# A change to a kernel

A Trainium2 kernel in raw Bass. Each change is traced through the code before it is run; then its result is given, and at the end why.

## The inputs

From the reference program:

~~~python
D_MODEL = 1024
BATCH = 1
SEQ = 1024
DEPTH = 1
N_MIXERS = 2
N_A_LAYERS = (DEPTH + N_MIXERS - 1) // N_MIXERS
N_B_LAYERS = DEPTH // N_MIXERS
A_HEADS = D_MODEL // 128
A_HEAD_DIM = 128
A_V_DIM = 128
Q_RANK = 256
KV_RANK = 256
IDX_HEADS = 8
IDX_DIM = 64
TOPK_MAX = 256
Q_BLOCK = 128
A_IN = Q_RANK + KV_RANK + IDX_DIM + IDX_HEADS
NUM_BUCKETS = 32
MAX_DISTANCE = 128
G_HEADS = 4
G_KD = D_MODEL // 2
G_VD = D_MODEL
G_DK = G_KD // G_HEADS
G_DV = G_VD // G_HEADS
G_RANK = 16
GATE_TAU = 16.0
CHUNK = 64
B_IN = 2 * G_KD + 2 * G_VD + G_RANK
D_FF = 2816
CONV_WIDTH = 3
EPS = 1e-6
N_META = 16
HEAD_DIM = 64
ATTN_HEADS = (D_MODEL // 2) // HEAD_DIM
KV_HEADS = 2
GQA_GROUP = ATTN_HEADS // KV_HEADS
ATTN_WIDTH = ATTN_HEADS * HEAD_DIM
KV_WIDTH = KV_HEADS * HEAD_DIM
LRU_WIDTH = D_MODEL // 2
LRU_BLOCKS = 8
LRU_BLOCK = LRU_WIDTH // LRU_BLOCKS
LRU_C = 8.0
CONV_WIDTH_2 = 4
WINDOW = 128
BLOCK = 128
PAD = BLOCK - N_META
MIX_WIDTH = ATTN_WIDTH + LRU_WIDTH
NEG = -1e30
def setup_inputs(seed=0):
    out = dict(first_inputs(seed))
    for name, value in second_inputs(seed + 1).items():
        if name != "x":
            out[name + "_2"] = value
    return out
def setup_inputs(seed=0):
    import zlib
    import numpy as np
    out = dict(_drawn_inputs(seed))
    spreads = {}
    factors = {'rel_bias': 3.861,
     'a_g_cq': 3.954,
     'g_mix': 2.908,
     'f_conv_b': 4.479,
     'b_a_2': 45.091,
     'b_x_2': 22.216,
     'attn_sinks_2': 8.0}
    for name, (base, spread) in spreads.items():
        noise = np.random.default_rng([zlib.crc32(name.encode()), seed]).standard_normal(out[name].shape)
        drawn = base * np.exp(spread * noise) if base else spread * noise
        out[name] = __import__('jax').numpy.asarray(drawn.astype(out[name].dtype))
    for name, factor in factors.items():
        out[name] = (out[name] * factor).astype(out[name].dtype)
    return out
~~~

## The kernel

This version passes the check below. Parts that the changes do not touch are left out, as marked.

~~~python
from contextlib import ExitStack
from math import ceil, log
import numpy as np
import concourse.bass as bass
from concourse import mybir
P = 128
F32 = mybir.dt.float32
F32R = mybir.dt.float32r
I32 = mybir.dt.int32
ALU = mybir.AluOpType
ACT = mybir.ActivationFunctionType
AX = mybir.AxisListType
# ... lines 13 to 41 left out
    def sb(self, stack, name, shape, dt=F32):
        self.n += 1
        return stack.enter_context(self.nc.sbuf_tensor(f"{name}_{self.n}", shape, dt))
    def sb_right(self, stack, name, shape, dt=F32):
# ... lines 46 to 115 left out
def select_keys(c, d, score, mask):
# ... lines 117 to 130 left out
    with ExitStack() as st:
# ... lines 132 to 134 left out
        names = ("count", "goal", "took", "step", "step_up", "pos", "neg", "sgn", "up", "down", "final", "above", "keep",
# ... lines 136 to 146 left out
        with nc.Block() as block:
# ... lines 148 to 154 left out
            def _(act):
                def count(i):
                    act.wait_ge(cand_s, i + 1)
                    for qt in ON_ACT:
                        nc.scalar.activation(at(junk, qt), at(score, qt), ACT.Sign, bias=one(cand[i % 2], qt),
                                             scale=1.0, accum_out=one(s["count"], qt)).then_inc(act_count, 1)
# ... lines 161 to 172 left out
                for i in range(LAST):
                    count(i)
# ... lines 175 to 183 left out
            def _(dve):
                def count(i):
                    dve.wait_ge(cand_s, i + 1)
                    for qt in on_dve:
                        nc.vector.tensor_scalar(at(junk, qt), at(score, qt), one(cand[i % 2], qt), None, ALU.is_ge,
                                                ALU.add, accum_out=one(s["count"], qt)).then_inc(dve_count, 1)
                def choose(i):
                    dve.wait_ge(dve_count, n_dve * (i + 1))
                    dve.wait_ge(act_count, n_act * (i + 1))
                    nc.vector.tensor_tensor(s["took"][:, :], s["count"][:, :], s["goal"][:, :], ALU.is_ge)\
# ... lines 194 to 223 left out
                dve.sem_inc(cand_s, 1)
                for i in range(LAST):
                    count(i)
# ... lines 227 to 240 left out
                for qt in ON_ACT:
                    op = nc.vector.tensor_scalar(at(junk, qt), at(score, qt), one(s["above"], qt), None, ALU.is_ge,
                                                 ALU.add, accum_out=one(s["count"], qt))
                op.then_inc(above_s, 1)
                dve.wait_ge(above_s, 1)
                nc.vector.tensor_scalar(s["took"][:, negated], s["count"][:, negated], float(TOPK), None, ALU.is_ge)\
# ... lines 247 to 263 left out
            def _(pool):
# ... lines 265 to 271 left out
                def next_pair(i):
                    then(nc.gpsimd.tensor_tensor(raised[i % 2][:, :], cand[i % 2][:, :], s["up"][:, :], ALU.mult))
                    then(nc.gpsimd.tensor_tensor(cand[(i + 1) % 2][:, :], cand[i % 2][:, :], s["down"][:, :], ALU.mult))
                    pool.sem_inc(next_s, 1)
# ... lines 276 to 281 left out
                pool.sem_inc(next_s, 1)
# ... lines 283 to 305 left out
                for i in range(FIRST_BIT, LAST):
# ... lines 307 to 316 left out
                    pool.sem_inc(next_s, 1)
# ... lines 318 to 346 left out
def front(c, d, work, first, idx):
# ... lines 348 to 392 left out
    A, B, C, S = pair
# ... lines 394 to 423 left out
    with st, nc.Block() as block:
# ... lines 425 to 490 left out
        def _(pe):
            def total(of, src, to, need, count):
                pe.wait_ge(need, count)
# ... lines 494 to 699 left out
        def _(dve):
# ... lines 701 to 718 left out
            def shift_kv_weights():
# ... lines 720 to 729 left out
                dve.sem_inc(shifted_s, 1)
# ... lines 731 to 832 left out
                        query(h + 1)
                        if h == 0:
                            dve.wait_ge(spread_s, 3)
                            dve.wait_ge(tkv_s, 2)
                            norm(tkv[0], 0, 3, A, ckv_n)
                            norm(tkv[1], 1, 4, A, ckv_n)
                    if h == 0 and 3 <= i < 5:
                        dve.wait_ge(ckv_hi_s, i - 2)
                        dve.wait_ge(ckv_n, i - 2)
                        low(tkv[i - 3], i - 3, "g_ckv", ckv_hi, ckv_lo, ckv_lo_s)
            dve.wait_ge(ckv_lo_s, 2)
    return cq_hi, cq_lo, ckv_hi, ckv_lo, mask, window, score
def attention(c, d, cq_hi, cq_lo, ckv_hi, ckv_lo, mask, window, o, wo_raw):
    nc = c.nc
    SCALE = HD ** -0.5
    EARLY = 6
    ROUNDS, TILES, AHEAD = HEADS // 2, 2 * QT, 2
    NEAR, PROBS, PT, HALVES = 4, 4, 2, 2
    with ExitStack() as st:
        raw = c.sb(st, "wh_raw", [P, 6 * P])
        w_hi = c.sb(st, "wh_hi", [P, 4 * P], F32R)
        w_lo = c.sb(st, "wh_lo", [P, 4 * P], F32R)
        w_v = c.sb(st, "wh_v", [P, 2 * P])
        ckv = c.sb(st, "ckv", [P, 2, T])
        proj_hi = [c.sb(st, f"proj_hi{b}", [P, 2, T], F32R) for b in range(2)]
        proj_lo = [c.sb(st, f"proj_lo{b}", [P, 2, T], F32R) for b in range(2)]
        proj_v = [c.sb(st, f"proj_v{b}", [P, T]) for b in range(2)]
        near = [c.sb(st, f"near{i}", [P, 2 * P]) for i in range(NEAR)]
        prob = [c.sb(st, f"prob{i}", [P, T]) for i in range(PROBS)]
        pt = [c.sb(st, f"pt{i}", [P, T]) for i in range(PT)]
        top_far, top, neg_top, total, inv = (c.sb(st, n, [P, QT]) for n in ("top_far", "top", "neg_top", "total", "inv"))
        ring = [c.ps(st, f"ring{i}", [P, 2, 512]) for i in range(2)]
        turned = c.ps(st, "turned", [P, T])
        out = [c.ps(st, f"head_out{i}", [P, 512]) for i in range(HALVES)]
        wo_loaded, w_loaded, w_hi_s, w_lo_s, full, free, proj_hi_s = (c.sem(n) for n in (
            "wo_first_loaded", "wh_loaded", "wh_hi", "wh_lo", "ring_full", "ring_free", "proj_hi_done"))
        near_s, far_top_s, neg_s, exp_s, inv_s, prob_s, turned_s, pt_s, pv_s, out_s, ckv_s = (
            c.sem(n) for n in ("near_done", "far_top_done", "neg_top_done", "exp_done", "inv_done",
                               "prob_done", "turned_done", "pt_done", "pv_done", "out_copied", "ckv_summed"))
        order = [(0, "proj", n) for n in range(3)]
        for hh in range(2):
            for qt in range(QT):
                if hh == 0 and qt == EARLY:
                    order += [(1, "proj", n) for n in range(3)]
                order.append((hh, "logits", qt))
        place = {use: u for u, use in enumerate(order)}
        PER = len(order)
        def tile(i, hh, qt):
            return i * (2 * QT) + (QT * hh + qt)
        def parts(qt):
            return max(0, (qt - 1) * P), (P if qt == 0 else 0)
        def rounds(eng, body):
            with eng.Fori(0, ROUNDS - 1) as i:
                body(i, False)
            body(ROUNDS - 1, True)
        def ahead(i, m, last, project, logits):
            if m >= TILES:
                if last:
                    return
                i, m = i + 1, m - TILES
            if m in (0, EARLY):
                project(i, int(m == EARLY))
            logits(i, m // QT, m % QT)
        with nc.Block() as block:
            @block.sync
            def _(sp):
                sp.dma_start(raw[:, :], d["w_heads"][0]).then_inc(w_loaded, 16)
                with sp.Fori(1, HEADS) as h:
                    sp.wait_ge(w_lo_s, h)
                    sp.dma_start(raw[:, :], d["w_heads"][h]).then_inc(w_loaded, 16)
                for n in range(2):
                    sp.dma_start(wo_raw[n][:, :], d["a_w_o"][n]).then_inc(wo_loaded, 16)
                sp.wait_ge(wo_loaded, 32)
            @block.gpsimd
            def _(pool):
                def weights(i, hh):
                    pool.wait_ge(w_hi_s, i * 2 + (hh + 1))
                    nc.gpsimd.tensor_tensor(w_lo[:, :], raw[:, 0:4 * P], f32(w_hi[:, :]), ALU.subtract)\
                        .then_inc(w_lo_s, 1)
                count = pool.alloc_register("near_count")
# ... lines 913 to 920 stand in the diff
                                            mask[:, mask_at(qt) + before:mask_at(qt + 1)], ALU.subtract)\
                        .then_inc(near_s, 1)
                def body(i, last):
                    for m in range(TILES):
                        if m == 2:
                            weights(i, 1)
                        if m == 10 and not last:
                            weights(i + 1, 0)
                        near_part(i, m // QT, m % QT)
                for k in range(2):
                    nc.gpsimd.tensor_tensor(ckv[:, k, :], f32(ckv_hi[:, k, :]), f32(ckv_lo[:, k, :]), ALU.add)\
                        .then_inc(ckv_s, 1)
                weights(0, 0)
                rounds(pool, body)
            @block.tensor
            def _(pe):
                def project(i, hh):
                    for n in range(3):
                        project_one(i, hh, n)
                def project_one(i, hh, n):
                    u = place[hh, "proj", n]
                    if n == 0:
                        pe.wait_ge(w_lo_s, i * 2 + (hh + 1))
                    pe.wait_ge(free, i * PER + (u + 1))
                    if n == 2:
                        for j in range(QT):
                            for k in range(2):
                                mm = nc.tensor.matmul(ring[u % 2][:, j // 4, (j % 4) * P:(j % 4 + 1) * P],
                                                      ckv[:, k, j * P:(j + 1) * P], w_v[:, k * P:(k + 1) * P],
                                                      start=(k == 0), stop=(k == 1))
                        mm.then_inc(full, 1)
                        return
                    x_hi, x_lo = (cq_hi, cq_lo) if n == 0 else (ckv_hi, ckv_lo)
                    for j in range(2):
                        for k in range(2):
                            ks = slice((2 * n + k) * P, (2 * n + k + 1) * P)
                            s = slice(j * 512, (j + 1) * 512)
                            mm = three_products(nc, ring[u % 2][:, j, :], w_hi[:, ks], w_lo[:, ks],
                                                x_hi[:, k, s], x_lo[:, k, s], k == 0, k == 1)
                    mm.then_inc(full, 1)
                def logits(i, hh, qt):
                    u = place[hh, "logits", qt]
                    pe.wait_ge(free, i * PER + (u + 1))
                    q = slice(qt * P, (qt + 1) * P)
                    for s0 in range(0, (qt + 1) * P, 512):
                        s = slice(s0, min(s0 + 512, (qt + 1) * P))
                        mm = three_products(nc, ring[u % 2][:, s0 // 512, 0:s.stop - s0], proj_hi[hh][:, 0, q],
                                            proj_lo[hh][:, 0, q], proj_hi[hh][:, 1, s], proj_lo[hh][:, 1, s],
# ... lines 969 to 975 stand in the diff
                                                 c.ident[:, :])
                    mm.then_inc(turned_s, 1)
                def times_v(i, hh, qt):
                    pe.wait_ge(pt_s, tile(i, hh, qt) + 2)
                    if qt % 4 == 0:
                        pe.wait_ge(out_s, i * 4 + (2 * hh + qt // 4 + 1))
                    for j in range(qt + 1):
                        s = slice(j * P, (j + 1) * P)
                        mm = nc.tensor.matmul(out[qt // 4][:, (qt % 4) * P:(qt % 4 + 1) * P], proj_v[hh][:, s],
                                              pt[qt % PT][:, s], start=(j == 0), stop=(j == qt))
                    mm.then_inc(pv_s, 1)
                def body(i, last):
                    for m in range(TILES):
                        ahead(i, m + AHEAD, last, project, logits)
                        turn(i, m // QT, m % QT)
                        if m:
                            times_v(i, (m - 1) // QT, (m - 1) % QT)
                    times_v(i, 1, QT - 1)
                pe.wait_ge(ckv_s, 2)
                for m in range(AHEAD):
                    ahead(0, m, False, project, logits)
                rounds(pe, body)
            @block.scalar
            def _(act):
                def weights(i, hh):
                    act.wait_ge(w_loaded, i * 32 + 16 * (hh + 1))
                    nc.scalar.copy(w_v[:, :], raw[:, 4 * P:6 * P])
                    nc.scalar.copy(w_hi[:, :], raw[:, 0:4 * P]).then_inc(w_hi_s, 1)
                def project(i, hh):
                    for n in range(2):
                        u = place[hh, "proj", n]
                        act.wait_ge(full, i * PER + (u + 1))
                        nc.scalar.activation(proj_hi[hh][:, n, :].rearrange("p (a b) -> p a b", a=2),
                                             ring[u % 2][:, :, :], ACT.Copy, scale=SCALE if n == 0 else 1.0)\
                            .then_inc(proj_hi_s, 1)
                    act.wait_ge(full, i * PER + (place[hh, "proj", 2] + 1))
                    if hh == 0:
                        weights(i, 1)
# ... lines 1014 to 1020 stand in the diff
                                         accum_out=total[:, qt:qt + 1]).then_inc(exp_s, 1)
                def copy_turned(i, hh, qt):
                    act.wait_ge(turned_s, tile(i, hh, qt) + (1 + PROBS))
                    act.wait_ge(pv_s, tile(i, hh, qt) + 1)
                    w = (qt + 1) * P
                    nc.scalar.copy(pt[qt % PT][:, 0:w], turned[:, 0:w]).then_inc(pt_s, 1)
                def output(i, hh, half):
                    act.wait_ge(pv_s, tile(i, hh, 4 * half + 4) + PT)
                    nc.scalar.copy(o[:, bass.ds(i * 2 + hh, 1), half * 512:(half + 1) * 512]
                                   .rearrange("p a n -> p (a n)"), out[half][:, :]).then_inc(out_s, 1)
                def body(i, last):
                    for m in range(TILES):
                        if (m + AHEAD) % TILES in (0, EARLY) and not (last and m + AHEAD == TILES):
                            if m + AHEAD < TILES:
                                project(i, 1)
                            else:
                                project(i + 1, 0)
                        copy_turned(i, m // QT, m % QT)
                        ahead(i, m + AHEAD, last, lambda i, hh: None, exp)
                        if m in (5, 9, 13):
                            output(i, (m - 2) // QT, (m - 2) % QT // 4)
                    output(i, 1, 1)
                act.sem_inc(out_s, HALVES)
                weights(0, 0)
                for m in range(AHEAD):
                    ahead(0, m, False, project, exp)
                rounds(act, body)
                act.wait_ge(out_s, HALVES * (HEADS + 1))
            @block.vector
            def _(dve):
                def project(i, hh):
                    for n in range(2):
                        u = place[hh, "proj", n]
                        dve.wait_ge(proj_hi_s, i * 4 + (2 * hh + n + 1))
                        to = proj_lo[hh][:, n, :].rearrange("p (a b) -> p a b", a=2)
                        top_part = f32(proj_hi[hh][:, n, :]).rearrange("p (a b) -> p a b", a=2)
                        nc.vector.scalar_tensor_tensor(to, ring[u % 2][:, :, :], SCALE if n == 0 else 1.0, top_part,
                                                       ALU.mult, ALU.subtract).then_inc(free, 1)
                    u = place[hh, "proj", 2]
                    dve.wait_ge(full, i * PER + (u + 1))
                    nc.vector.tensor_copy(proj_v[hh][:, :].rearrange("p (a b) -> p a b", a=2), ring[u % 2][:, :, :])\
                        .then_inc(free, 1)
                def logits(i, hh, qt):
                    u = place[hh, "logits", qt]
                    before, j0 = parts(qt)
                    w = (qt + 1) * P
                    src = ring[u % 2][:, :, :].rearrange("p a b -> p (a b)")
                    dve.wait_ge(full, i * PER + (u + 1))
                    first = -BIG
                    dve.reg_mov(count, tile(i, hh, qt) + 1)
                    dve.wait_ge(free, 2)
                    dve.wait_ge(near_s, count)
                    dve.wait_ge(turned_s, count)
                    if before:
                        nc.vector.tensor_tensor_reduce(prob[qt % PROBS][:, 0:before], src[:, 0:before],
                                                       mask[:, mask_at(qt):mask_at(qt) + before], 1.0, -BIG,
                                                       ALU.subtract, ALU.max, top_far[:, qt:qt + 1])\
                            .then_inc(far_top_s, 1)
                        first = top_far[:, qt:qt + 1]
                        dve.reg_mov(count, i * (2 * (QT - 2)) + ((QT - 2) * hh + qt - 1))
                        dve.wait_ge(free, 2)
                        dve.wait_ge(far_top_s, count)
                    nc.vector.tensor_tensor_reduce(prob[qt % PROBS][:, before:w], src[:, before:w],
                                                   near[qt % NEAR][:, j0:2 * P], 1.0, first,
                                                   ALU.add, ALU.max, top[:, qt:qt + 1]).then_inc(free, 1)
                    dve.wait_ge(free, i * PER + (u + 1 + 2))
                    nc.vector.tensor_scalar(neg_top[:, qt:qt + 1], top[:, qt:qt + 1], -1.0, None, ALU.mult)\
                        .then_inc(neg_s, 1)
                def normalize(i, hh, qt):
                    w = (qt + 1) * P
                    dve.wait_ge(exp_s, tile(i, hh, qt) + 1)
                    nc.vector.reciprocal(inv[:, qt:qt + 1], total[:, qt:qt + 1]).then_inc(inv_s, 1)
                    dve.wait_ge(inv_s, tile(i, hh, qt) + 1)
                    nc.vector.tensor_scalar(prob[qt % PROBS][:, 0:w], prob[qt % PROBS][:, 0:w], inv[:, qt:qt + 1], None,
# ... lines 1095 to 1101 stand in the diff
                def body(i, last):
                    for m in range(TILES):
                        ahead(i, m + AHEAD, last, project, logits)
                        if m + 1 < TILES:
                            normalize(i, (m + 1) // QT, (m + 1) % QT)
                        elif not last:
                            normalize(i + 1, 0, 0)
                for m in range(AHEAD):
                    ahead(0, m, False, project, logits)
                normalize(0, 0, 0)
                rounds(dve, body)
class OutWeights:
    def __init__(self, c, st, d):
        self.c, self.d = c, d
        self.raw = [c.sb(st, f"o_raw{h}", [P, KT * P]) for h in range(2)]
        self.hi = [c.sb(st, f"o_hi{h}", [P, KT * P], F32R) for h in range(2)]
        self.lo = [c.sb(st, f"o_lo{h}", [P, KT * P], F32R) for h in range(2)]
    def signals(self):
        self.loaded, self.hi_s, self.lo_s = (self.c.sem(n) for n in ("wo_first_loaded", "wo_first_hi", "wo_first_lo"))
    def sync(self, sp):
        for n in range(2):
            sp.dma_start(self.raw[n][:, :], self.d["w_out_2"][n]).then_inc(self.loaded, 16)
    def scalar(self, act):
        act.wait_ge(self.loaded, 32)
        for n in range(2):
            self.c.nc.scalar.copy(self.hi[n][:, :], self.raw[n][:, :]).then_inc(self.hi_s, 1)
    def gpsimd(self, pool):
        for n in range(2):
            pool.wait_ge(self.hi_s, n + 1)
            self.c.nc.gpsimd.tensor_tensor(self.lo[n][:, :], self.raw[n][:, :], f32(self.hi[n][:, :]), ALU.subtract)\
                .then_inc(self.lo_s, 1)
        pool.wait_ge(self.lo_s, 2)
P1, P2, P7, P6, P5, P3, P4 = range(7)
RAW_KIND = (P1, P2, P4)
EARLY = 8
SIZES_1, SIZES_2 = (3, 7), (4, 5, 6)
DOWN_1 = (P1, P2, P7, P6, P5, P3, P4)
DOWN_2 = (P1, P2, P7, P6, P5, P3, P4)
BLOCK = {P1: 0, P2: 2, P7: 6, P6: 5, P5: 4, P3: 3, P4: 7}
class Units:
    def __init__(self, n_up, sizes, down_order, pool_until):
        self.n_up, self.sizes, self.down_order, self.pool_until = n_up, sizes, down_order, pool_until
        self.up = [(x, i) for x in range(EARLY) for i in (P1, P2)]
        self.up += [(x, i) for x in range(n_up) for i in range(7) if x >= EARLY or i > P2]
        self.first_down = len(self.up)
        self.down, self.place, self.pairs, first = [], {}, [], 0
        for q, size in enumerate(sizes):
            self.pairs.append(range(first, first + size))
            for j in range(size):
                self.place[n_up + first + j] = (q, j)
            self.down += [(n_up + p, i) for i in down_order for p in self.pairs[-1]]
            first += size
        self.all = self.up + self.down
        self.at = {key: n for n, key in enumerate(self.all)}
        pool = dve = 0
        self.low, self.combined = [], {}
        for n, (w, i) in enumerate(self.all):
            if self.on_pool(n):
                pool += 1
                self.low.append(pool)
            else:
                dve += 1
                self.low.append(dve)
            if i not in RAW_KIND:
                self.combined[n] = len(self.combined) + 1
    def on_pool(self, n):
        return n < self.pool_until and self.all[n][1] in RAW_KIND
    def down_at(self, q, i, j):
        return self.at[(self.n_up + self.pairs[q][j], i)]
    def step(self, n):
        w, i = self.all[n]
        return 7 * self.place[w][0] + self.down_order.index(i)
def mixer_out_ffn(c, d, work, xs, first_out):
    nc = c.nc
    HALF, PAIRS, N = KT // 2, FF2 // 2, 2 * KT
    LAST = PAIRS - 1
    units = Units(PAIRS, SIZES_2, DOWN_2, 7 * PAIRS)
    UP, ALL = units.first_down, len(units.all)
    GROUPS, ENDS = len(SIZES_2), len(SIZES_2) - 1
    with ExitStack() as st:
        def at(name, offset, shape, dt=F32):
# ... lines 1183 to 1316 left out
        with nc.Block() as block:
# ... lines 1318 to 1673 left out
            def _(act):
# ... lines 1675 to 1702 left out
                def weights_high(n):
# ... lines 1704 to 1708 left out
                    if i in (P1, P2) and w < EARLY:
                        if w == 0:
                            act.wait_ge(first_loaded, 16)
                        else:
                            buffer, f = EARLY_AT[w]
                            act.wait_ge(raw_s[buffer][f], 16 * EARLY_AT[1:w + 1].count((buffer, f)))
# ... lines 1715 to 1926 left out
            def _(dve):
# ... lines 1928 to 1942 left out
                def residual(a, k, count):
# ... lines 1944 to 1947 left out
                    dve.wait_ge(mixed, count)
# ... lines 1949 to 2309 left out
def shift_conv(nc, dve, out, src, width, taps, bias, sem, count):
    n = len(taps)
    nc.vector.tensor_scalar(out[:, 0:width], src[:, 0:width], taps[n - 1], bias, ALU.mult, ALU.add).then_inc(sem, 1)
    for back in range(1, n):
        dve.wait_ge(sem, count + back)
# ... lines 2315 to 2385 left out
    def at(self, name, offset, shape, dt=F32):
# ... lines 2387 to 2390 left out
def middle(c, d, work, xs, mixer, places, wo_raw):
# ... lines 2392 to 2400 left out
    with ExitStack() as st:
# ... lines 2402 to 2540 left out
        with nc.Block() as block:
# ... lines 2542 to 2980 left out
            def _(act):
# ... lines 2982 to 2989 left out
                def weights_high(n):
# ... lines 2991 to 2995 left out
                    if i in (P1, P2) and w < EARLY:
                        if w == 0:
                            act.wait_ge(first_loaded, 16)
                        else:
                            buffer, f = EARLY_AT[w]
                            act.wait_ge(raw_s[buffer][f], 16 * EARLY_AT[1:w + 1].count((buffer, f)))
# ... lines 3002 to 3037 left out
                def part_high(i, kk, count):
                    act.wait_ge(full_s, count)
# ... lines 3040 to 3336 left out
            def _(dve):
# ... lines 3338 to 3567 left out
                def fold_total(kind, a, first, tiles, count):
                    if tiles[0] == 0:
                        dve.wait_ge(back[2 * a + first // HALF], 16 * HALF)
                        dve.wait_ge(folded, count)
# ... lines 3572 to 3904 left out
def window_attention(c, q_hi, q_lo, kv, o, first_out):
# ... lines 3906 to 3909 left out
    UNITS, AHEAD, PROBS = 2 * QT, 2, 4
    with ExitStack() as st:
# ... lines 3912 to 3927 left out
        s_s, top_s, neg_s, exp_s, sum_s, prob_s, t_s, pt_s, pv_s, out_s = (c.sem(n) for n in (
# ... lines 3929 to 3932 left out
        with nc.Block() as block:
# ... lines 3934 to 3959 left out
            def _(pe):
# ... lines 3961 to 3981 left out
                def turn(n):
                    pe.wait_ge(prob_s, n // 2 + 1)
# ... lines 3984 to 4014 left out
            def _(act):
# ... lines 4016 to 4026 left out
                def exp(m):
                    act.wait_ge(neg_s, 2 * m + 2)
# ... lines 4029 to 4058 left out
            def _(dve):
# ... lines 4060 to 4066 left out
                def logits(m):
# ... lines 4068 to 4078 left out
                    nc.vector.tensor_scalar(neg_top[:, cols], top[:, cols], -1.0, None, ALU.mult).then_inc(neg_s, 1)
                    nc.vector.tensor_tensor(sink_m[:, cols], sinks, top[:, cols], ALU.subtract).then_inc(neg_s, 1)
                def normalize(m):
# ... lines 4082 to 4091 left out
                    op.then_inc(prob_s, 1)
# ... lines 4093 to 4200 left out
~~~

## The check

Each version is built for the chip and then run in the instruction-level simulator with its race detector on. The run must end, and the outputs must be finite and agree with the reference within bounds. A version can fail by a data race, a semaphore race, a deadlock, NaN or inf, wrong values, a read of memory that it has not written, or a refusal by the build. The simulator fills memory that was never written with NaN and refuses most reads of bytes that still belong to an earlier tile. The race detector takes semaphore waits and drains, with what follows from them, as order. Queue order serves between TensorE's matmuls and transposes, except in the row-tile case below; on another engine it does not order a compute instruction's write after an earlier compute instruction's read, whatever the distance. It also counts as data races, when nothing orders them, two engines on one PSUM bank and 32-partition quadrant, reads included; two matmuls from different row tiles of one tiling mode into one bank and quadrant; and two Pool instructions in which different Q7 cores both read or both write the same 16 partitions, the cores being counted from each operand's start partition. A wait on an engine's compute instruction covers its earlier compute instructions. Most reads of SBUF or PSUM bytes last written under another tensor's name are refused, padding included.

## Change 1, to the kernel above

~~~diff
--- before.py
+++ after.py
@@ -913,8 +913,8 @@
                 def near_part(i, hh, qt):
                     before, j0 = parts(qt)
                     pool.reg_mov(count, tile(i, hh, qt) + 1)
-                    pool.wait_ge(neg_s, NEAR)
-                    pool.wait_ge(neg_s, count)
+                    pool.wait_ge(prob_s, NEAR)
+                    pool.wait_ge(prob_s, count)
                     nc.gpsimd.tensor_tensor(near[qt % NEAR][:, j0:2 * P],
                                             window[:, bass.ds(i * 2 + hh, 1), j0:2 * P]
                                             .rearrange("p a j -> p (a j)"),
@@ -969,7 +969,7 @@
                                             True, True)
                     mm.then_inc(full, 1)
                 def turn(i, hh, qt):
-                    pe.wait_ge(prob_s, tile(i, hh, qt) + 1)
+                    pe.wait_ge(prob_s, tile(i, hh, qt) + (1 + NEAR))
                     pe.wait_ge(pt_s, tile(i, hh, qt) + 1)
                     for j in range(qt + 1):
                         mm = nc.tensor.transpose(turned[:, j * P:(j + 1) * P], prob[qt % PROBS][:, j * P:(j + 1) * P],
@@ -1014,7 +1014,7 @@
                     elif not isinstance(i, int):
                         weights(i + 1, 0)
                 def exp(i, hh, qt):
-                    act.wait_ge(neg_s, tile(i, hh, qt) + (1 + NEAR))
+                    act.wait_ge(neg_s, tile(i, hh, qt) + 1)
                     w = (qt + 1) * P
                     nc.scalar.activation(prob[qt % PROBS][:, 0:w], prob[qt % PROBS][:, 0:w], ACT.Exp,
                                          bias=neg_top[:, qt:qt + 1], scale=1.0,
@@ -1095,7 +1095,7 @@
                                             ALU.mult).then_inc(prob_s, 1)
                 count = dve.alloc_register("logits_count")
                 dve.sem_inc(free, 2)
-                dve.sem_inc(neg_s, NEAR)
+                dve.sem_inc(prob_s, NEAR)
                 dve.sem_inc(pv_s, PT)
                 dve.sem_inc(turned_s, PROBS)
                 dve.sem_inc(pt_s, 1)
~~~

### Trace

1. The diff, hunk by hunk.
 - `near_part` (Pool): both waits move from `neg_s` to `prob_s`, with values `NEAR` and `count` unchanged; it writes `near[qt % NEAR]`.
 - `turn` (PE): threshold on `prob_s` goes from tile+1 to tile+5; it reads `prob[qt % PROBS]`.
 - `exp` (ACT): threshold on `neg_s` goes from tile+5 to tile+1; it reads and writes `prob`, reads `neg_top`, and writes `total`.
 - DVE prologue: `dve.sem_inc(neg_s, NEAR)` becomes `dve.sem_inc(prob_s, NEAR)`. No shape, bank or allocation changes.

2. Constants. HD is 128, heads are 8, QT is 8, TILES is 16, ROUNDS is 4, so tiles t run 0 to 63. NEAR and PROBS are 4 and 8 % 4 = 0, so the slots are t % 4 throughout.

3. Do both semaphores count consistently? `neg_s` is incremented once per tile in `logits` and no longer has a head start, so tile t brings it to t+1, which `exp` waits for. `prob_s` starts with 4 and gets one from the last instruction of `normalize`, so tile t brings it to t+5, which `turn` waits for. First trip: `exp(0)` at 1, `turn(0)` at 5. Middle t=20: 21 and 25. Last t=63: 64 and 68. Each is the same event as before the change.

4. Is `near` still free when rewritten? `near_part(t)` waits for `prob_s >= t+1`. Tiles 0 to 3 need 1 to 4, met by the head start. Tile 4 needs 5, which is `normalize(0)`; tile 20 needs 21, `normalize(16)`; tile 63 needs 64, `normalize(59)`. The reader of the slot is `logits(t-4)`, on DVE, in the `tensor_tensor_reduce` with `near[qt % NEAR]`. It comes earlier on DVE than `normalize(t-4)`, and a wait on an engine's compute instruction covers its earlier compute instructions. It is also explicit: `dve.wait_ge(free, i * PER + (u + 1 + 2))` precedes `neg_s`, `exp` waits for that, and `normalize` waits for `exp_s`.

5. Can the later release of `near` close a cycle? DVE runs logits(0), logits(1), normalize(0), then for each m logits(m+2), normalize(m+1). So logits(t) is preceded by normalize(t-2), and normalize(t-4) is earlier still. logits(4) needs near(4), which needs normalize(0), issued before logits(2). Across a round, logits 16 comes at m=14 and needs normalize(12), issued at m=11; the round's last step issues `normalize(i + 1, 0, 0)`. That chain goes only backwards.

6. What does normalize(t-4) itself need? exp(t-4), which ACT issues after copy_turned(t-6). That needs turn(t-6), which needs normalize(t-6) and, on PE, logits(t-4) issued before it. PE logits(t-4) waits for `free` from DVE's use two places earlier. None of these needs near(t). At start-up exp(0) and exp(1) precede any copy, so normalize(0) can run.

7. Do the Pool's weight steps get stuck behind the later wait? `weights(i, 1)` follows near_part 1 of the round, which needs at most the previous round's normalize 13, while PE uses it at `ahead` 6 (body m=4). `weights(i + 1, 0)` follows near_part 9, needing normalize(5); PE wants it at body m=14, and ACT's high part comes from `project(i, 1)` at m=4. For that, PE's project at m=4 needs only `weights(i, 1)`. At m=4 PE waits for neither near_part 9 nor anything after it.

8. Does the head start race with the increments? DVE executes `sem_inc` in the prologue, before any `normalize`, and both are on DVE. Pool's first wait at `NEAR` is met by the head start, since no normalize increment can come ahead of it; after that, small counts are already passed. PE's first threshold, 5, needs normalize(0). From there normalize increments come in sequence on DVE, each behind its own `inv_s` wait. No other engine increments `prob_s` in the printed block, and `neg_s` is left with one incrementer.

9. Did the removed `neg_s` wait on Pool protect anything else? Pool writes `w_lo` behind `w_hi_s`, which ACT raises after `full` for the third projection, covering PE's reads. `mask` and `window` are only read. `prob` slot reuse stays with `dve.wait_ge(turned_s, count)`. `total` and `neg_top` reuse, eight tiles apart, rests on `exp(t)` waiting for logits(t) and on normalize(t-8) having waited for `exp_s`. The replacing event is later than the removed one, so no coverage shrinks.

10. New operands: none; every engine keeps its instructions and memories, and `count` keeps its register.

11. Weighing: the only real movement is that `near` is released after normalize(t-4) instead of after `neg_top`. The riskiest access is Pool's rewrite of `near[qt % NEAR]`, closed by `pool.wait_ge(prob_s, count)`, and the possible cycle is closed by normalize running two tiles behind logits. The forecast is a pass.

Verdict before the run: it passes the check (chance of passing: 95 in 100).

### Result

The version passed the check. It also gave the right result on a Trainium2 chip.

## Why change 1 passed

A near version failed with a data race:

~~~text
RaceCondition: Single-core race (core 0)
WRITE(near0_210) without proper synchronization with prior op READ(near0_210) which is DVE instruction #354, but this WRITE is only synchronized with DVE instructions through #351.
[cut]
~~~

From that version to this one:

~~~diff
--- before.py
+++ after.py
@@ -914,5 +914,5 @@
                     before, j0 = parts(qt)
                     pool.reg_mov(count, tile(i, hh, qt) + 1)
-                    pool.wait_ge(prob_s, 1 + NEAR)
+                    pool.wait_ge(prob_s, NEAR)
                     pool.wait_ge(prob_s, count)
                     nc.gpsimd.tensor_tensor(near[qt % NEAR][:, j0:2 * P],
@@ -970,5 +970,5 @@
                     mm.then_inc(full, 1)
                 def turn(i, hh, qt):
-                    pe.wait_ge(prob_s, tile(i, hh, qt) + (2 + NEAR))
+                    pe.wait_ge(prob_s, tile(i, hh, qt) + (1 + NEAR))
                     pe.wait_ge(pt_s, tile(i, hh, qt) + 1)
                     for j in range(qt + 1):
@@ -1096,5 +1096,5 @@
                 count = dve.alloc_register("logits_count")
                 dve.sem_inc(free, 2)
-                dve.sem_inc(prob_s, 1 + NEAR)
+                dve.sem_inc(prob_s, NEAR)
                 dve.sem_inc(pv_s, PT)
                 dve.sem_inc(turned_s, PROBS)
~~~

The riskiest access is Pool's rewrite of `near[qt % NEAR]` for tile 4, the first tile to reuse a slot. The last reader of slot 0 is `logits` of tile 0 on DVE.

Pool waits with `pool.wait_ge(prob_s, count)`, where count is 5 for tile 4. The prologue's `dve.sem_inc(prob_s, NEAR)` gives 4, so the fifth increment must come from the last instruction of `normalize(0, 0, 0)`. DVE issues that after the read, behind waits on `free`, `neg_s` (through ACT) and `exp_s`. By the check's rule, a wait on an engine's compute instruction covers its earlier compute instructions.

In the near version `dve.sem_inc(prob_s, 1 + NEAR)` already gives 5, so tile 4's write needs no `normalize`. The message fits: a write of `near0` against DVE #354, synchronized only through #351. That is likely tile 4's write against tile 0's read; the message names no tile. From tile 5 on, even that version waits for normalize(t-5), which DVE issues after logits(t-4), so tile 4 is the exposed one.

No cycle closes, since `logits` of tile t already waits through `turned_s` for turn(t-4), which needs normalize(t-4).

The passing version also ran correctly on the chip; the near version on a chip is not run.

The trace in hindsight. The forecast was right. Step 4 decided it: tile 4 needs 5, the head start gives 4, so normalize(0) must finish, and its reader `logits(0)` comes earlier on DVE. Step 3's counts hold: 1, 21, 64 for `neg_s` and 5, 25, 68 for `prob_s`.

Step 7 is false in "PE's project at m=4 needs only `weights(i, 1)`": `project_one` also has `pe.wait_ge(free, i * PER + (u + 1))`. At u = 9 in the first round that needs 10, which after the head start of 2 means eight completed uses, the last being logits of tile 4. That does not depend on near_part 9, so the conclusion stands.

The pass settles the doubts over a cycle and over the head start in steps 5 to 8.

To carry over. When a slot's release moves to another semaphore that gets one increment per tile and is waited for at tile+1, check that its head start equals the slot count: for the first reused tile the wait must need one real increment, issued after the slot's last read.
